# A change to a kernel

A Trainium2 kernel in Tile. Each change is traced through the code before it is run; then its result is given, and at the end why.

## The inputs

From the reference program:

~~~python
D_MODEL = 1024
BATCH = 1
SEQ = 256
DEPTH = 2
ATT_HEADS = 8
ATT_HEAD_DIM = 64
ATT_WIDTH = ATT_HEADS * ATT_HEAD_DIM
MOBA_BLOCK = 256
MOBA_TOPK = 3
MOBA_Q_CHUNK = 32
RET_HEADS = 4
RET_HEAD_DIM = 128
RET_WIDTH = RET_HEADS * RET_HEAD_DIM
RET_CHUNK = 128
ROPE_BASE = 10000.0
IN_PROJ_WIDTH = 3 * ATT_WIDTH + 4 * RET_WIDTH
D_FF = 2816
N_EXPERTS = 8
TOP_K = 2
EXPERT_D_FF = 2816
MOE_GROUP = 128
EPS = 1e-6
kernel_name = "hymba_moba_retnet_moe_adaln"
_drawn_inputs = setup_inputs
def setup_inputs(seed: int = 0) -> dict:
    key = jax.random.key(seed)
    ks = jax.random.split(key, 20)
    n_dense = (DEPTH + 1) // 2
    n_moe = DEPTH // 2
    D = D_MODEL
    def nrm(k, shape, scale):
        return jax.random.normal(k, shape, jnp.float32) * scale
    return {
        "x": nrm(ks[0], (BATCH, SEQ, D), 1.0),
        "c": nrm(ks[1], (BATCH, D), 1.0),
        "norm_mix_g": 1.0 + nrm(ks[2], (DEPTH, D), 0.05),
        "norm_ffn_g": 1.0 + nrm(ks[3], (DEPTH, D), 0.05),
        "ada_w": nrm(ks[4], (DEPTH, D, 6 * D), 0.5 * D ** -0.5),
        "ada_b": nrm(ks[5], (DEPTH, 6 * D), 0.02),
        "w_in": nrm(ks[6], (DEPTH, D, IN_PROJ_WIDTH), D ** -0.5),
        "w_out": nrm(ks[7], (DEPTH, ATT_WIDTH + RET_WIDTH, D), (ATT_WIDTH + RET_WIDTH) ** -0.5),
        "att_out_g": 1.0 + nrm(ks[8], (DEPTH, ATT_WIDTH), 0.05),
        "ret_out_g": 1.0 + nrm(ks[9], (DEPTH, RET_WIDTH), 0.05),
        "ffn_w_gate": nrm(ks[10], (n_dense, D, D_FF), D ** -0.5),
        "ffn_w_up": nrm(ks[11], (n_dense, D, D_FF), D ** -0.5),
        "ffn_w_down": nrm(ks[12], (n_dense, D_FF, D), D_FF ** -0.5),
        "router_w": nrm(ks[13], (n_moe, D, N_EXPERTS), D ** -0.5),
        "moe_w_gate": nrm(ks[14], (n_moe, N_EXPERTS, D, EXPERT_D_FF), D ** -0.5),
        "moe_w_up": nrm(ks[15], (n_moe, N_EXPERTS, D, EXPERT_D_FF), D ** -0.5),
        "moe_w_down": nrm(ks[16], (n_moe, N_EXPERTS, EXPERT_D_FF, D), EXPERT_D_FF ** -0.5),
        "final_norm_g": 1.0 + nrm(ks[17], (D,), 0.05),
    }
def setup_inputs(seed=0):
    import zlib
    import numpy as np
    out = dict(_drawn_inputs(seed))
    spreads = {}
    factors = {'ret_out_g': 3.415, 'att_out_g': 3.289, 'norm_ffn_g': 3.251}
    for name, (base, spread) in spreads.items():
        noise = np.random.default_rng([zlib.crc32(name.encode()), seed]).standard_normal(out[name].shape)
        drawn = base * np.exp(spread * noise) if base else spread * noise
        out[name] = __import__('jax').numpy.asarray(drawn.astype(out[name].dtype))
    for name, factor in factors.items():
        out[name] = (out[name] * factor).astype(out[name].dtype)
    return out
~~~

## The kernel

This version passes the check below. Parts that the changes do not touch are left out, as marked.

~~~python
import math
from contextlib import ExitStack
import numpy as np
import concourse.bass as bass
import concourse.tile as tile
from concourse import mybir
from concourse._compat import with_exitstack
F32 = mybir.dt.float32
F32R = mybir.dt.float32r
BF = mybir.dt.bfloat16
I32 = mybir.dt.int32
U32 = mybir.dt.uint32
AF = mybir.ActivationFunctionType
OP = mybir.AluOpType
AX = mybir.AxisListType
D = 1024
KD = 8
NF = 11
NE = 8
EPS = 1e-6
RAW_BUFS = 5
SH1, SC1, G1, SH2, SC2, G2 = range(6)
IN_COLS = {"q_a": 0, "k_a": 512, "v_a": 1024, "q_r": 1536, "k_r": 2048, "v_r": 2560, "g_r": 3072}
IN_ORDER = ("v_a", "v_r", "q_a", "k_a", "q_r", "k_r", "g_r")
def _interleave(pe, ada):
    out, j = [], 0
    for i, u in enumerate(pe):
        out.append(u)
        while j < len(ada) and (j + 1) * len(pe) <= (i + 1) * len(ada):
            out.append(ada[j])
            j += 1
    return out + ada[j:]
def unit_list():
    def ada(l, *vs):
        return [("ada", l, v, u) for v in vs for u in range(4)]
    def w_in(l, order=IN_ORDER):
        us = []
        for n in order:
            kind = "qk" if n in ("q_a", "k_a") else "in"
            us += [(kind, l, IN_COLS[n], h) for h in range(2)]
        return us
    def swiglu(e):
        us = [("gu", e, 0, 0), ("gu", e, 0, 1)]
        for c in range(NF):
            if c + 1 < NF:
                us += [("gu", e, c + 1, 0), ("gu", e, c + 1, 1)]
            us.append(("dn", e, c, 0))
        return us
    def w_out(l):
        return [("out", l, p, n) for p in range(2) for n in range(2)]
    us = []
    for j in range(4):
        us += [("ada0", 0, 0, j), ("ada0", 0, 1, j), ("vq", 0, 0, j)]
        if j % 2:
            us.append(("in", 0, IN_COLS["k_a"], j // 2))
    us += _interleave(w_in(0, ("v_r", "q_r", "k_r", "g_r")), ada(0, G1, SH2))
    a, wo = ada(0, SC2), w_out(0)
    us += wo[:1] + a[:2] + wo[1:2] + a[2:] + wo[2:]
    us += _interleave(swiglu(-1), ada(0, G2) + ada(1, SH1, SC1, G1, SH2, SC2))
    us += _interleave(w_in(1), ada(1, G2)) + w_out(1)
    for e in range(NE):
        us += swiglu(e)
    return us
UNITS = unit_list()
N_MAIN = len(UNITS)
C_C, C_NMG, C_NFG, C_AG, C_RG, C_RW, C_AB = 0, 8, 24, 40, 48, 56, 120
N_COLS = 216
K_ID, K_COS, K_SIN, K_DM, K_TRI, K_IOTA, K_I8, K_FOLD = 0, 128, 384, 640, 1664, 1792, 1920, 1928
N_K = K_FOLD + 64
# ... lines 70 to 81 left out
):
    nc = tc.nc
    V, S, PE, PL = nc.vector, nc.scalar, nc.tensor, nc.gpsimd
    cst = ctx.enter_context(tc.tile_pool(name="cst", bufs=1))
    sb = ctx.enter_context(tc.tile_pool(name="sb", bufs=1))
    pp = ctx.enter_context(tc.tile_pool(name="pp", bufs=1, space=bass.MemoryType.PSUM))
    ctx.enter_context(tc.manual_schedule())
    def big(tag, shape, dt=F32, bufs=1):
        return sb.tile(shape, dt, tag=tag, name=tag, bufs=bufs)
    def small(n, tag, bufs=2, dt=F32):
        return sb.tile([128, n], dt, tag=tag, name=tag, bufs=bufs)
    class Ring:
        def __init__(self, tiles):
            self.tiles, self.i = tiles, 0
        def __call__(self):
            t = self.tiles[self.i % len(self.tiles)]
            self.i += 1
            return t
    def pool_bank():
        return pp.tile([128, 512], F32, tag="mm", name="mm", bufs=4)
    src = {"mm": pool_bank}
    def bank(tag="mm"):
        if tag == "mm":
            return src["mm"]()
        return pp.tile([128, 512], F32, tag=tag, name=tag, bufs=1)
    raws = [cst.tile([128, 2048], F32, name=f"raw{i}") for i in range(RAW_BUFS)]
    his = [cst.tile([128, 2048], F32R, name=f"hi{i}") for i in range(3)]
    los = [cst.tile([128, 2048], F32R, name=f"lo{i}") for i in range(3)]
    acc_t, acc_done = {}, []
    class Stream:
        dma = split = part = ready = used = held = 0
        def copy(self):
            o = Stream()
            o.__dict__.update(self.__dict__)
            return o
        def load(self):
            if self.dma < N_MAIN:
                nc.sync.dma_start(raws[self.dma % RAW_BUFS], w[self.dma])
                self.dma += 1
        def can_step(self):
            if self.split >= N_MAIN:
                return False
            return UNITS[self.split][0].startswith("ada") or self.ready < self.used + 3 - self.held
        def step(self):
            u = UNITS[self.split]
            t = raws[self.split % RAW_BUFS]
            p = self.part
            last = 1
            if u[0] == "ada":
                _, l, v, q = u
                if q == 0 and p == 0:
                    acc_t[l, v] = big("acc", [128, D], F32, 2)
                    if v in (G1, G2):
                        gates[l, v] = big("gate", [128, D], F32, 2)
                        nc.scalar.dma_start(gates[l, v], bass.AP(tensor=ada_b.tensor,
                                                                 offset=ada_b.offset + (6 * l + v) * D,
                                                                 ap=[[0, 128], [1, D]]))
                mul_acc(acc_t[l, v], t[:, p * D:(p + 1) * D], 2 * q + p)
                if q == 3 and p == 1:
                    acc_done.append((l, v, self.used + 2))
            elif u[0] == "ada0":
                _, _, h, j = u
                mul_acc(acc_t[j], t[:, p * 512:(p + 1) * 512], 4 * h + p)
                last = 3
            else:
                c = slice(p * D, (p + 1) * D)
                hi, lo = his[self.ready % 3][:, c], los[self.ready % 3][:, c]
                S.activation(hi, t[:, c], AF.Copy)
                V.tensor_tensor(lo, t[:, c], hi.bitcast(F32), OP.subtract)
                self.ready += p
            self.part += 1
            if p == last:
                self.part = 0
                self.split += 1
                self.load()
        def get(self, n=1):
            self.held = 0
            while self.ready < self.used + n:
                self.step()
            us = [(his[(self.used + i) % 3], los[(self.used + i) % 3]) for i in range(n)]
            self.used += n
            self.held = n
            return us
    cur = {"st": Stream()}
    def get(n=1):
        us = cur["st"].get(n)
        return us if n > 1 else us[0]
    def pump(n=1, free=0):
        st = cur["st"]
        st.held -= free
        if n and st.ready <= st.used and st.held < 2:
            n += 1
        for _ in range(n):
            if st.can_step():
                st.step()
    def mul_acc(a, wt, k):
        if k == 0:
            V.tensor_scalar(a, wt, csilu[:, 0:1], None, op0=OP.mult)
        else:
            V.scalar_tensor_tensor(a, wt, csilu[:, k:k + 1], a, op0=OP.mult, op1=OP.add)
    xs = cst.tile([128, 2, D], F32)
    ct = cst.tile([128, N_COLS], F32)
    kt = cst.tile([128, N_K], F32)
    kbt = cst.tile([128, 256], BF)
    S.dma_start(ct, cols)
    S.dma_start(kt[:, 0:128], kf[:, 0:128])
    xr = x.rearrange("(t p) d -> p t d", p=128)
    for t in range(2):
        nc.sync.dma_start(xs[:, t], xr[:, t])
    for _ in range(RAW_BUFS):
        cur["st"].load()
    ident = kt[:, K_ID:K_ID + 128]
    cosb = kt[:, K_COS:K_COS + 256].rearrange("p (t c) -> p t c", t=2)
    sinb = kt[:, K_SIN:K_SIN + 256].rearrange("p (t c) -> p t c", t=2)
    dmask = kt[:, K_DM:K_DM + 1024].rearrange("p (h c) -> p h c", h=4)
    tri = kt[:, K_TRI:K_TRI + 128]
    iota = kt[:, K_IOTA:K_IOTA + 128]
    iota8 = kt[:, K_I8:K_I8 + 8]
    fold = kt[:, K_FOLD:K_FOLD + 64]
    identb = kbt[:, 0:128]
    cmask = kbt[:, 128:256]
    ones = cst.tile([128, 128], F32)
    PL.memset(ones, 1.0)
    mhalf = cst.tile([128, 8], F32)
    PL.memset(mhalf, -0.5)
    for p in range(2):
        a = big("acc", [128, D], F32, 2)
        for q in range(2):
            acc_t[2 * p + q] = a[:, 512 * q:512 * q + 512]
    csilu = cst.tile([128, 8], F32)
    S.activation(csilu, ct[:, C_C:C_C + 8], AF.Silu)
    gates = {}
    ab = {(l, i): cst.tile([128, 16], F32, name=f"ab{l}{i}") for l in range(2) for i in range(2)}
    def bias_cols(l, v, ps, k0, k1):
        t = ab[l, 0 if v < 3 else 1]
        b0 = C_AB + 48 * l + 8 * v
        bias = ct[:, b0 + k0:b0 + k1]
        if v in (SH1, SH2):
            V.tensor_tensor(t[:, 8 + k0:8 + k1], ps, bias, OP.add)
        else:
            g0 = (C_NMG if v == SC1 else C_NFG) + 8 * l
            V.scalar_tensor_tensor(t[:, k0:k1], ps, 1.0, bias, op0=OP.add, op1=OP.add)
            V.tensor_tensor(t[:, k0:k1], t[:, k0:k1], ct[:, g0 + k0:g0 + k1], OP.mult)
    def red_cols(l, v, tag="mm"):
        a = acc_t[l, v]
        ps = bank(tag)
        for k in range(KD):
            PE.matmul(ps[:, k:k + 1], a[:, k * 128:(k + 1) * 128], ones[:, 0:1], start=True, stop=True)
        bias_cols(l, v, ps[:, 0:8], 0, 8)
    def red_gate(l, v, tag="mm"):
        a, g = acc_t[l, v], gates[l, v]
        for n in range(2):
            c = slice(n * 512, (n + 1) * 512)
            ps = bank(tag)
            PE.matmul(ps, ones, a[:, c], start=True, stop=True)
            V.tensor_tensor(g[:, c], ps, g[:, c], OP.add)
    def flush_acc(now=False, tag="mm"):
        while acc_done and (now or acc_done[0][2] <= cur["st"].used):
            l, v, _ = acc_done.pop(0)
            (red_gate if v in (G1, G2) else red_cols)(l, v, tag)
            if (l, v) == (1, SC2):
                router_prep()
    def rstd(ss, n, width):
        v = small(8, "rv", 4)
        r = small(8, "rr", 4)
        V.tensor_scalar(v[:, :n], ss[:, :n], 1.0 / width, EPS, op0=OP.mult, op1=OP.add)
        PL.tensor_tensor(r[:, :n], v[:, :n], mhalf[:, :n], op=OP.pow)
        return r
    def x_rstd(t):
        ss = small(3, "ss", 4)
        for n in range(2):
            j = big("wp", [128, 512], F32, 4)
            S.activation(j, xs[:, t, n * 512:(n + 1) * 512], AF.Square, accum_out=ss[:, n:n + 1])
        V.tensor_tensor(ss[:, 2:3], ss[:, 0:1], ss[:, 1:2], OP.add)
        return rstd(ss[:, 2:3], 1, D)
    def x_scale(t, r, eng=None):
        xn = []
        for b in range(2):
            xb = big("wf", [128, 512], F32, 3)
            src_x = xs[:, t, b * 512:(b + 1) * 512]
            if eng is S:
                S.activation(xb, src_x, AF.Copy, scale=r[:, 0:1])
            else:
                V.tensor_scalar(xb, src_x, r[:, 0:1], None, op0=OP.mult)
            xn.append(xb)
        return xn
    def x_transpose(t, xn):
        bs = []
        for b in range(2):
            ps = bank(("da", "db", "dc", "dd")[2 * t + b])
            for k in range(4):
                PE.transpose(ps[:, k * 128:(k + 1) * 128], xn[b][:, k * 128:(k + 1) * 128], ident)
            bs.append(ps)
        return bs
    def split_store(hf, hi, lo):
        V.tensor_copy(hi, hf)
        V.tensor_tensor(lo, hf, hi.bitcast(F32), OP.subtract)
    def norm_affine(bs, t, key, hh, hl):
        a = ab[key]
        for b in range(2):
            hf = big("wp", [128, 4, 128], F32, 4)
            for k in range(4):
                kk = 4 * b + k
                S.activation(hf[:, k, :], bs[b][:, k * 128:(k + 1) * 128], AF.Identity,
                             bias=a[:, 8 + kk:9 + kk], scale=a[:, kk:kk + 1])
            sl = (slice(None), slice(4 * b, 4 * b + 4), slice(t * 128, (t + 1) * 128))
            split_store(hf, hh[sl], hl[sl])
    def mm3(ps, xh, xl, wh, wl, first, last):
        PE.matmul(ps, xh, wh, start=first, stop=False)
        PE.matmul(ps, xh, wl, start=False, stop=False)
        PE.matmul(ps, xl, wh, start=False, stop=last)
    def cut(u, k):
        return u[0].rearrange("p (k n) -> p k n", k=k), u[1].rearrange("p (k n) -> p k n", k=k)
    fills = []
    def tick(n=1):
        if fills:
            f = fills.pop(0)
            if f is not None:
                f()
        pump(n)
    def hT_pair(tag_h="H", tag_l="L"):
        return big(tag_h, [128, 8, 256], F32R), big(tag_l, [128, 8, 256], F32R)
    def residual(t, n, ps, g):
        c = slice(n * 512, (n + 1) * 512)
        tmp = big("wp", [128, 512], F32, 4)
        V.tensor_tensor(tmp, ps, g[:, c], OP.mult)
        V.tensor_tensor(xs[:, t, c], xs[:, t, c], tmp, OP.add)
    def mixer(l, hh, hl, begin, after):
        def tok(t, k):
            return hh[:, k, t * 128:(t + 1) * 128], hl[:, k, t * 128:(t + 1) * 128]
        def tok_unit(ps, u, half, t):
            wh, wl = cut(u, 4)
            for kk in range(4):
                k = 4 * half + kk
                xh, xl = tok(t, k)
                mm3(ps[t], xh, xl, wh[:, kk], wl[:, kk], k == 0, k == 7)
                if kk % 2:
                    tick()
        def tok_chunk(ps=None, halves=(0, 1)):
            ps = ps or [bank(), bank()]
            for half in halves:
                u = get()
                for t in range(2):
                    tok_unit(ps, u, half, t)
                flush_acc()
            return ps
        def tr_evac(dst, m0, ps, scale):
            S.activation(dst[:, m0:m0 + 2, :], ps.rearrange("p (m n) -> p m n", m=2), AF.Copy, scale=scale)
        def tr_mm(o, wh, wl, c, k, kk, skip=False):
            PE.matmul(o, wh[:, kk, c], hh[:, k, :], start=k == 0 and not skip, stop=False, skip_group_check=True)
            PE.matmul(o, wl[:, kk, c], hh[:, k, :], start=False, stop=False, skip_group_check=True)
            PE.matmul(o, wh[:, kk, c], hl[:, k, :], start=False, stop=k == 7, skip_group_check=True)
        def tr_chunk(dst, scale):
            for half in range(2):
# ... lines 336 to 343 left out
                tr_evac(dst, 2 * half, ps, scale)
                flush_acc()
        u1 = big("U1", [128, 2, 2, 512])
        va, oa = u1[:, 0], u1[:, 1]
        u0 = big("U0", [128, 2, 4, 256])
        qT, kT = u0[:, 0], u0[:, 1]
        def put(dst, ps, func=AF.Copy):
            for t in range(2):
                S.activation(dst[:, t], ps[t], func)
        if l == 0:
            pv = [bank("da"), bank("db")]
            pq = [bank("dc"), bank("dd")]
            pk = [bank(), bank()]
            for j in range(4):
                u = begin(j)
                wh, wl = cut(u, 2)
                for part in range(3):
                    wp = (wh, wl, wh)[part]
                    for kk in range(2):
                        k = 2 * j + kk
                        for t in range(2):
                            PE.matmul(pv[t], tok(t, k)[part // 2], wp[:, kk, 0:512],
                                      start=k == 0 and part == 0, stop=k == 7 and part == 2)
                for m in range(4):
                    for kk in range(2):
# ... lines 369 to 371 left out
                if j % 2 == 0:
                    mid0(j)
                else:
                    u = get()
                    wh, wl = cut(u, 4)
                    for m in range(4):
                        for kk in range(4):
                            k = 2 * (j - 1) + kk
                            tr_mm(pk[m // 2][:, (m % 2) * 256:(m % 2) * 256 + 256], wh, wl,
                                  slice(m * 128, (m + 1) * 128), k, kk, skip=m % 2 == 1)
                        if m == 1 and kk == 3:
                            mid0(j)
            put(va, pv)
# ... lines 385 to 420 left out
        def att_t(h):
            ps = bank(("dc", "dd")[h % 2])
            p = Pt.pop(h)
            for b in range(3):
                PE.transpose(ps[:, b * 128:(b + 1) * 128], p[:, b * 128:(b + 1) * 128], ident)
            pT = big("fh", [128, 384], F32, 2)
            S.activation(pT, ps[:, 0:384], AF.Copy)
            TPt[h] = (ps, pT)
        def att_pv(h):
            ps, pT = TPt.pop(h)
            vs = slice(h * 64, (h + 1) * 64)
            PE.matmul(ps[:, 384:448], pT[:, 0:128], va[:, 0, vs], start=True, stop=True)
            PE.matmul(ps[:, 448:512], pT[:, 128:256], va[:, 0, vs], start=True, stop=False)
            PE.matmul(ps[:, 448:512], pT[:, 256:384], va[:, 1, vs], start=False, stop=True)
            V.reciprocal(rs[:, h:h + 9:8], sums[:, h:h + 9:8])
            for t in range(2):
                i = 8 * t + h
                S.activation(oa[:, t, vs], ps[:, 384 + 64 * t:448 + 64 * t], AF.Copy, scale=rs[:, i:i + 1])
        def att_step(i):
            def f():
                if i < 8:
                    att_s(i)
                if 0 <= i - 2 < 8:
                    att_t(i - 2)
                if 0 <= i - 3 < 8:
                    att_pv(i - 3)
            return f
        u4 = {}
        def att_norm():
            ss = small(2, "ssa", 1)
            for t in range(2):
                j = big("wp", [128, 512], F32, 4)
                S.activation(j, oa[:, t, :], AF.Square, accum_out=ss[:, t:t + 1])
            r = rstd(ss, 2, 512)
            for t in range(2):
                V.tensor_scalar(oa[:, t, :], oa[:, t, :], r[:, t:t + 1], None, op0=OP.mult)
        def head_out(srct, t, ps, hi, lo, g0):
            for k in range(4):
                PE.transpose(ps[:, k * 128:(k + 1) * 128], srct[:, t, k * 128:(k + 1) * 128], ident)
            hf = big("wp", [128, 4, 128], F32, 4)
            for k in range(4):
                S.activation(hf[:, k, :], ps[:, k * 128:(k + 1) * 128], AF.Copy, scale=ct[:, g0 + k:g0 + k + 1])
            split_store(hf, hi[:, :, t * 128:(t + 1) * 128], lo[:, :, t * 128:(t + 1) * 128])
        def att_out(t):
            def f():
                if t == 0:
                    u4["a"] = big("U4", [128, 2, 4, 256], F32R)
                o = u4["a"]
                head_out(oa, t, bank(("dc", "dd")[t]), o[:, 0], o[:, 1], C_AG + 4 * l)
            return f
        att = [att_step(i) for i in range(11)] + [att_norm, None, None, att_out(0), att_out(1)]
        def rotary(dst, ps):
            put(dst, ps)
            for t in range(2):
                d4 = dst[:, t].rearrange("p (h c) -> p h c", h=4)
                tmp = big("wp", [128, 4, 128], F32, 4)
                V.tensor_tensor(tmp[:, :, 0:64], d4[:, :, 64:128],
                                sinb[:, t, None, 0:64].to_broadcast([128, 4, 64]), OP.mult)
                V.tensor_tensor(tmp[:, :, 64:128], d4[:, :, 0:64],
                                sinb[:, t, None, 64:128].to_broadcast([128, 4, 64]), OP.mult)
                V.tensor_tensor(d4, d4, cosb[:, t, None, :].to_broadcast([128, 4, 128]), OP.mult)
                V.tensor_tensor(d4, d4, tmp, OP.add)
        rT, sT, inn = {}, {}, {}
        def ret_t(h):
            ps = bank(("da", "db")[h % 2])
            c = slice(h * 128, (h + 1) * 128)
            for i, (s, t) in enumerate(((qr, 0), (qr, 1), (kr, 0), (kr, 1))):
                PE.transpose(ps[:, i * 128:(i + 1) * 128], s[:, t, c], ident)
            r = big("wp", [128, 512], F32, 4)
            S.activation(r, ps, AF.Copy)
            rT[h] = r
        def ret_s(h):
            ps = bank(("dc", "dd")[h % 2])
            r = rT.pop(h)
            PE.matmul(ps[:, 0:256], r[:, 256:384], r[:, 0:256], start=True, stop=True)
            PE.matmul(ps[:, 256:384], r[:, 384:512], r[:, 128:256], start=True, stop=True)
            s = big("fl" if h < 2 else "wf", [128, 384], F32, 2 if h < 2 else 3)
            V.tensor_tensor(s[:, 0:256], ps[:, 0:256], dmask[:, h, :], OP.mult)
            V.tensor_tensor(s[:, 256:384], ps[:, 256:384], dmask[:, h, 0:128], OP.mult)
            sT[h] = s
        def ret_step(i):
            def f():
                if i < 4:
                    ret_t(i)
                if 0 <= i - 1 < 4:
                    ret_s(i - 1)
            return f
        def ret_inner(h):
            if h == 0:
                inn[0], inn[1] = bank("da"), bank("db")
            s = sT.pop(h)
            c = slice(h * 128, (h + 1) * 128)
            PE.matmul(inn[0][:, c], s[:, 0:128], vr[:, 0, c], start=True, stop=True)
            PE.matmul(inn[1][:, c], s[:, 128:256], vr[:, 0, c], start=True, stop=False)
            PE.matmul(inn[1][:, c], s[:, 256:384], vr[:, 1, c], start=False, stop=True)
        rr = {}
        def ret_stats():
            ss = small(8, "ssr", 1)
            for t in range(2):
                j = big("wp", [128, 512], F32, 4)
                for h in range(4):
                    c = slice(h * 128, (h + 1) * 128)
                    S.activation(j[:, c], inn[t][:, c], AF.Square, accum_out=ss[:, 4 * t + h:4 * t + h + 1])
            rr[0] = rstd(ss, 8, 128)
        def ret_mult(t):
            for h in range(4):
                c = slice(h * 128, (h + 1) * 128)
                V.scalar_tensor_tensor(orr[:, t, c], inn[t][:, c], rr[0][:, 4 * t + h:4 * t + h + 1], gr[:, t, c],
                                       op0=OP.mult, op1=OP.mult)
        def ret_out(t):
            if t == 0:
                u4["r"] = big("U0", [128, 2, 4, 256], F32R)
            o = u4["r"]
            head_out(orr, t, bank(("dc", "dd")[t]), o[:, 0], o[:, 1], C_RG + 4 * l)
        att = [None, None] + att
        if l == 0:
            fills.extend(att)
            put(vr, tok_chunk())
        else:
            put(vr, tok_chunk(first, (1,)))
            tr_chunk(qT, 0.125)
            tr_chunk(kT, 1.0)
            fills.extend(att)
        u2 = big("U2", [128, 2, 2, 512])
        qr, kr = u2[:, 0], u2[:, 1]
        orr = qr
        rotary(qr, tok_chunk())
        rotary(kr, tok_chunk())
        fills.extend(ret_step(i) for i in range(5))
        fills.extend([lambda: (ret_inner(0), ret_inner(1)), lambda: (ret_inner(2), ret_inner(3)), ret_stats])
        put(gr, tok_chunk(), AF.Silu)
        pw = {(t, n): bank() for n in range(2) for t in range(2)}
        def out_unit(t, n, o, u, first, last, f=None):
            wh, wl = cut(u, 4)
            c = slice(t * 128, (t + 1) * 128)
            for k in range(4):
                mm3(pw[t, n], o[:, 0, k, c], o[:, 1, k, c], wh[:, k], wl[:, k], first and k == 0, last and k == 3)
                if f is not None and k % 2:
                    f()
        while len(fills) > 4:
            tick()
        ua = get()
        for t in range(2):
            out_unit(t, 0, u4["a"], ua, True, False, tick)
        while fills:
            tick()
        flush_acc(True)
        ub = get()
        g = gates[l, G1]
        ret_mult(0)
        ret_mult(1)
        out_unit(0, 1, u4["a"], ub, True, False)
        ret_out(0)
        out_unit(1, 1, u4["a"], ub, True, False)
        uc, ud = get(2)
        ret_out(1)
        flush_acc(True, "db")
        out_unit(0, 0, u4["r"], uc, False, True)
        residual(0, 0, pw[0, 0], g)
        out_unit(0, 1, u4["r"], ud, False, True)
        residual(0, 1, pw[0, 1], g)
        after(0)
        out_unit(1, 0, u4["r"], uc, False, True)
        after(1)
        pump(2, 1)
        residual(1, 0, pw[1, 0], g)
        out_unit(1, 1, u4["r"], ud, False, True)
        residual(1, 1, pw[1, 1], g)
        after(2)
        pump(2, 1)
    class Norm:
        def __init__(self, key):
            self.key, self.r, self.b, self.h = key, {}, {}, None
        def stats(self, t, eng=None):
            self.r[t] = x_scale(t, x_rstd(t), eng)
        def trans(self, t):
            self.b[t] = x_transpose(t, self.r[t])
        def affine(self, t):
            if self.h is None:
                self.h = hT_pair()
            norm_affine(self.b[t], t, self.key, *self.h)
        def after(self, i):
            if i == 0:
                self.stats(0)
            elif i == 1:
                self.trans(0)
                self.affine(0)
            else:
                self.stats(1)
        def late(self, i):
            if i == 1:
                self.trans(1)
                self.affine(1)
        def tok(self, t):
            hh, hl = self.h
            c = slice(t * 128, (t + 1) * 128)
            return hh[:, :, c], hl[:, :, c]
    def gu_pass(ps, xh, xl, u, half):
        wh, wl = cut(u, 4)
        for kk in range(4):
            k = 4 * half + kk
            mm3(ps, xh[:, k], xl[:, k], wh[:, kk], wl[:, kk], k == 0, k == 7)
            if kk % 2:
                pump()
# ... lines 625 to 630 left out
    def gu_evac(ps):
        f = ring["wf"]()
        S.activation(f[:, 0:256], ps[:, 0:256], AF.Silu)
        V.tensor_tensor(f[:, 256:512], f[:, 0:256], ps[:, 256:512], OP.mult)
        return f
    def gu_trans(fs):
        n = len(fs)
        ps = bank()
        p4 = ps[:, :256 * n].rearrange("p (k t c) -> p k t c", k=2, t=n)
        for t, f in enumerate(fs):
            for k in range(2):
                PE.transpose(p4[:, k, t, :], f[:, 256 + k * 128:384 + k * 128], ident)
# ... lines 643 to 647 left out
    def down_mm(dn, fh, fl, u, c):
        wh, wl = cut(u, 2)
        for j in range(2):
            ns = slice(j * 512, (j + 1) * 512)
            for k in range(2):
                mm3(dn[j], fh[:, k], fl[:, k], wh[:, k, ns], wl[:, k, ns], c == 0 and k == 0, c == NF - 1 and k == 1)
            pump()
    def dense_ffn(nm, after):
        dn = [[bank("da"), bank("db")], [bank("dc"), bank("dd")]]
        fs, ft = {}, {}
        def evac(c, pss):
            fs[c] = [gu_evac(ps) for ps in pss]
        def gu(c, pss, halves):
            for half in halves:
                u = get()
                for t in range(2):
                    gu_pass(pss[t], *nm.tok(t), u, half)
                    if half == 1 and c == NF - 1:
                        fs.setdefault(c, []).append(gu_evac(pss[t]))
                if half == halves[0]:
                    ft[c - 1] = gu_trans(fs.pop(c - 1))
                flush_acc()
            if c < NF - 1:
                evac(c, pss)
        def down(c, t, u):
            if t is not None and c == NF - 1:
                fh, fl = ft[c, t]
                down_mm(dn[t], fh[:, :, 0], fl[:, :, 0], u, c)
            else:
                fh, fl = ft[c]
                for tt in range(2) if t is None else (t,):
                    down_mm(dn[tt], fh[:, :, tt], fl[:, :, tt], u, c)
        us = get(3)
        p0, p1 = [bank(), bank()], [bank(), bank()]
        for t in range(2):
            for half in range(2):
                gu_pass(p0[t], *nm.tok(t), us[half], half)
            fs.setdefault(0, []).append(gu_evac(p0[t]))
            if t == 0:
                nm.late(1)
            gu_pass(p1[t], *nm.tok(t), us[2], 0)
        pump(2, 3)
        gu(1, p1, (1,))
        down(0, None, get())
        for c in range(1, NF - 2):
            gu(c + 1, [bank(), bank()], (0, 1))
            down(c, None, get())
            flush_acc()
        gu(NF - 1, [bank(), bank()], (0, 1))
        c = NF - 1
        flush_acc(True)
        u9, u10 = get(2)
        g = gates[0, G2]
        for t in range(2):
            ft[c, t] = gu_trans([fs[c][t]])
            down(c - 1, t, u9)
            if t == 1:
                pump(2, 1)
                after(1)
            down(c, t, u10)
            residual(t, 0, dn[t][0], g)
            residual(t, 1, dn[t][1], g)
            after(0 if t == 0 else 2)
    rp = {}
    def router_prep():
        a = ab[1, 1]
        rw = ct[:, C_RW:C_RW + 64].rearrange("p (k e) -> p k e", e=8)
        aw = cst.tile([128, 8, 8], F32, name="aw")
        V.tensor_tensor(aw, rw, a[:, 0:8, None].to_broadcast([128, 8, 8]), OP.mult)
        ps = bank()
        for k in range(8):
            PE.matmul(ps[:, 0:8], a[:, 8 + k:9 + k].to_broadcast([128, 128]), rw[:, k, :], start=k == 0, stop=k == 7)
        bw = cst.tile([128, 8], F32, name="bw")
        V.tensor_copy(bw, ps[:, 0:8])
        rp["aw"], rp["bw"] = aw, bw
    hh, hl = hT_pair()
    xT = big("U4", [128, 8, 256])
    hf0 = big("wp", [128, 2, 256], F32, 4)
    def ada0(j):
        st = cur["st"]
        while st.split <= UNITS.index(("ada0", 0, 1, j)):
            st.step()
    def red0(j):
        ps = bank()
        for i in range(4):
            PE.matmul(ps[:, i:i + 1], acc_t[j][:, i * 128:(i + 1) * 128], ones[:, 0:1], start=True, stop=True)
        bias_cols(0, SH1, ps[:, 0:2], 2 * j, 2 * j + 2)
        bias_cols(0, SC1, ps[:, 2:4], 2 * j, 2 * j + 2)
    def begin0(j):
        a = ab[0, 0]
        if j == 0:
            nm = Norm((0, 0))
            for t in range(2):
                nm.stats(t, S)
            for t in range(2):
                nm.trans(t)
                for b in range(2):
                    S.activation(xT[:, 4 * b:4 * b + 4, t * 128:(t + 1) * 128],
                                 nm.b[t][b].rearrange("p (k c) -> p k c", k=4), AF.Copy)
            ada0(0)
            red0(0)
        u = get()
        for k in range(2 * j, 2 * j + 2):
            ac, bc = a[:, k:k + 1], a[:, 8 + k:9 + k]
            S.activation(hh[:, k], xT[:, k], AF.Identity, bias=bc, scale=ac)
            V.tensor_scalar(hf0[:, k % 2], xT[:, k], ac, bc, op0=OP.mult, op1=OP.add)
        k = slice(2 * j, 2 * j + 2)
        V.tensor_tensor(hl[:, k], hf0, hh[:, k].bitcast(F32), OP.subtract)
        return u
    def mid0(j):
        if j < 3:
            ada0(j + 1)
            red0(j + 1)
        if j == 2:
            S.dma_start(kt[:, 128:N_K], kf[:, 128:N_K])
            S.dma_start(kbt, kb)
    nm = Norm((0, 1))
    mixer(0, hh, hl, begin0, nm.after)
    nm1 = Norm((1, 0))
    dense_ffn(nm, nm1.after)
    xnh, xnl, xt1 = {}, {}, {}
    rt = cst.tile([128, 96], F32)
    lg, m8, msk = rt[:, 0:16], rt[:, 16:32], rt[:, 32:48]
    idf, wts, tw, pos = rt[:, 48:52], rt[:, 52:60], rt[:, 60:76], rt[:, 76:92]
    idx = cst.tile([128, 16], U32)
    sel = cst.tile([128, 2, 2, 8], F32)
    rmo = {}
    def moe_stats(t):
        rmo[t] = x_rstd(t)
    def moe_logits(t):
        if t == 0:
            xt1["t"] = big("H", [128, 8, 256])
        xT = xt1["t"]
        for b in range(2):
            ps = bank(("da", "db", "dc", "dd")[2 * t + b])
            for k in range(4):
                kk = 4 * b + k
                PE.transpose(ps[:, k * 128:(k + 1) * 128], xs[:, t, kk * 128:(kk + 1) * 128], ident)
            S.activation(xT[:, 4 * b:4 * b + 4, t * 128:(t + 1) * 128], ps.rearrange("p (k c) -> p k c", k=4), AF.Copy)
        ps = bank("dc" if t == 0 else "da")
        for k in range(8):
            PE.matmul(ps[:, 0:8], xT[:, k, t * 128:(t + 1) * 128], rp["aw"][:, k, :], start=k == 0, stop=k == 7)
        s = slice(8 * t, 8 * t + 8)
        V.scalar_tensor_tensor(lg[:, s], ps[:, 0:8], rmo[t][:, 0:1], rp["bw"], op0=OP.mult, op1=OP.add)
        V.max(m8[:, s], lg[:, s])
        V.max_index(idx[:, s], m8[:, s], lg[:, s])
        V.tensor_copy(idf[:, 2 * t:2 * t + 2], idx[:, 8 * t:8 * t + 2])
        for j in range(2):
            V.tensor_scalar(sel[:, t, j], iota8, idf[:, 2 * t + j:2 * t + j + 1], None, op0=OP.is_equal)
        V.tensor_tensor(msk[:, s], sel[:, t, 0], sel[:, t, 1], OP.add)
    def moe_xn(t):
        if t == 0:
            xnh[0] = big("U1", [128, 2, D], F32R)
            xnl[0] = big("U3", [128, 2, D], F32R)
        S.activation(xnh[0][:, t], xs[:, t], AF.Copy, scale=rmo[t][:, 0:1])
        V.scalar_tensor_tensor(xnl[0][:, t], xs[:, t], rmo[t][:, 0:1], xnh[0][:, t].bitcast(F32),
                               op0=OP.mult, op1=OP.subtract)
    def moe_after(i):
        if i == 0:
            moe_stats(0)
        elif i == 1:
            moe_logits(0)
        else:
            moe_stats(1)
            moe_xn(0)
# ... lines 813 to 823 left out
    cnt = cst.tile([128, 1], F32)
    cnti = cst.tile([128, 9], I32)
    V.tensor_copy(cnti[:, 0:8], ps[:, 16:24])
    V.tensor_reduce(cnt, ps[:, 16:24], AX.X, OP.max)
    V.tensor_copy(cnti[:, 8:9], cnt)
    dns = [[bank("da"), bank("db")], [bank("dc"), bank("dd")]]
    src["mm"] = Ring([pool_bank() for _ in range(4)])
    ring["wf"] = Ring([big("wf", [128, 512], F32, 3) for _ in range(3)])
    ring["fh"] = Ring([big("fh", [128, 512], F32R, 2) for _ in range(2)])
# ... lines 833 to 847 left out
    for o in ohp:
        PL.tensor_copy(o[:, 0, 0:1], ones[:, 0:1])
    for t in src["mm"].tiles + dns[0] + dns[1]:
        V.memset(t[:, 0:1], 0.0)
    def onehots(p):
        o = ohp[p % 2]
        for t in range(2):
            for i in range(2):
                c = 8 * t + 2 * p + i
                V.tensor_scalar(o[:, t, i * 128:(i + 1) * 128], iota, pos[:, c:c + 1], msk[:, c:c + 1],
                                op0=OP.is_equal, op1=OP.mult)
    def gather_mm(r, k, o0, o1):
        c = slice(k * 128, (k + 1) * 128)
        PE.matmul(r, xnh[:, 0, c], o0, start=True, stop=False)
        PE.matmul(r, xnl[:, 0, c], o0, start=False, stop=False)
        PE.matmul(r, xnh[:, 1, c], o1, start=False, stop=False)
        PE.matmul(r, xnl[:, 1, c], o1, start=False, stop=True)
# ... lines 865 to 876 left out
    def softmax2():
        V.tensor_tensor(wts[:, 0:2], m8[:, 1:16:8], m8[:, 0:16:8], OP.subtract)
        S.activation(wts[:, 2:4], wts[:, 0:2], AF.Exp)
        V.tensor_scalar(wts[:, 4:6], wts[:, 2:4], 1.0, None, op0=OP.add)
        V.reciprocal(wts[:, 6:8], wts[:, 4:6])
        V.tensor_tensor(wts[:, 2:4], wts[:, 2:4], wts[:, 6:8], OP.mult)
        for t in range(2):
            s = slice(8 * t, 8 * t + 8)
            V.tensor_scalar(tw[:, s], sel[:, t, 0], wts[:, 6 + t:7 + t], None, op0=OP.mult)
            V.scalar_tensor_tensor(tw[:, s], sel[:, t, 1], wts[:, 2 + t:3 + t], tw[:, s],
                                   op0=OP.mult, op1=OP.add)
    onehots(0)
    for b in range(4):
        gather(0, b)
    softmax2()
    def y_evac(dn):
        for j in range(2):
            c = slice(j * 512, (j + 1) * 512)
            S.activation(ys[0][:, c], dn[j], AF.Copy)
            V.tensor_tensor(ys[1][:, c], dn[j], ys[0][:, c].bitcast(F32), OP.subtract)
    def slot_trans(o0, o1):
        ps = bank()
        PE.transpose(ps[:, 0:128], o0.bitcast(F32), ident)
        PE.transpose(ps[:, 128:256], o1.bitcast(F32), ident)
        S.activation(oTs, ps[:, 0:256], AF.Copy)
    def expert_slots(e):
        o = ohp[(e // 2) % 2]
        i = slice((e % 2) * 128, (e % 2) * 128 + 128)
        slot_trans(o[:, 0, i], o[:, 1, i])
    def combine(e, t, n):
        ps = bank()
        c = slice(n * 512, (n + 1) * 512)
        ts = slice(t * 128, (t + 1) * 128)
        PE.matmul(ps, oTs[:, ts], ys[0][:, c], start=True, stop=False)
        PE.matmul(ps, oTs[:, ts], ys[1][:, c], start=False, stop=True)
        i = 8 * t + e
        V.scalar_tensor_tensor(facc[:, t, c], ps, tw[:, i:i + 1], facc[:, t, c], op0=OP.mult, op1=OP.add)
    oo = ring["fl"].tiles[0][:, 256:512].rearrange("p (t c) -> p t c", t=2)
    fo = Ring([f[:, 256:512].rearrange("p (k c) -> p k c", k=2) for f in ring["fh"].tiles])
    def over_slots(e, base):
        for t in range(2):
            c = 8 * t + e
            p1 = rt[:, 92 + t:93 + t]
            V.tensor_scalar(p1, pos[:, c:c + 1], -float(base), None, op0=OP.add)
            for i in range(2):
                V.tensor_scalar(oo[:, t, i * 64:(i + 1) * 64], iota[:, 0:64], p1, msk[:, c:c + 1],
                                op0=OP.is_equal, op1=OP.mult)
    def over_gather(b):
        ps = bank()
        hf = ring["wp"]()[:, 0:256].rearrange("p (k c) -> p k c", k=4)
        for j in range(4):
            gather_mm(ps[:, j * 64:(j + 1) * 64], 4 * b + j, oo[:, 0, 0:64], oo[:, 1, 0:64])
        for j in range(4):
            k = 4 * b + j
            S.activation(hf[:, j], ps[:, j * 64:(j + 1) * 64], AF.Identity,
                         bias=a2[:, 8 + k:9 + k], scale=a2[:, k:k + 1])
        split_store(hf, xo[:, 4 * b:4 * b + 4, 0:64], xo[:, 4 * b:4 * b + 4, 64:128])
    def over_gu(ps, u, half):
        wh, wl = cut(u, 4)
        for kk in range(4):
            k = 4 * half + kk
            PE.matmul(ps, xo[:, k], wh[:, kk], start=k == 0, stop=False)
            PE.matmul(ps, xo[:, k], wl[:, kk], start=False, stop=k == 7)
    def over_evac(ps):
        f = ring["wp"]()
        S.activation(f, ps, AF.Copy)
        return f
    def over_trans(f):
        ps = bank()
        for i in range(4):
            PE.matmul(ps[:, i * 64:(i + 1) * 64], f[:, i * 128:(i + 1) * 128], fold, start=True, stop=True)
        s = ring["wf"]()
        S.activation(s[:, 0:128], ps[:, 0:128], AF.Silu)
        V.tensor_tensor(s[:, 128:256], s[:, 0:128], ps[:, 128:256], OP.mult)
        f2 = fo()
        split_store(s[:, 128:256].rearrange("p (k c) -> p k c", k=2), f2[:, :, 0:64], f2[:, :, 64:128])
        return f2
    def over_down(dn, f2, u, c):
        wh, wl = cut(u, 2)
        for j in range(2):
            ns = slice(j * 512, (j + 1) * 512)
            for k in range(2):
                PE.matmul(dn[j], f2[:, k], wh[:, k, ns], start=c == 0 and k == 0, stop=False)
                PE.matmul(dn[j], f2[:, k], wl[:, k, ns], start=False, stop=c == NF - 1 and k == 1)
    def expert(e, over):
        hh, hl = xgp[(e // 2) % 2]
# ... lines 963 to 965 left out
        if e:
            fills.append(lambda: (y_evac(do), expert_slots(e - 1)))
            fills.append(None)
            for t in range(2):
                for n in range(2):
                    fills.append(lambda t=t, n=n: combine(e - 1, t, n))
        if e % 2 == 1 and e < NE - 1:
            p = e // 2 + 1
            fills.extend([] if over else [None] * 8)
            fills.append(lambda: onehots(p))
            for b in range(4):
                fills.append(lambda b=b: gather(p, b))
        if over:
            tick(0)
# ... lines 980 to 983 left out
        def gu(c):
            ps = bank()
            po = bank() if over else None
            for half in range(2):
                u = get()
                gu_pass(ps, xh, xl, u, half)
                if half == 0 and c - 1 in fs:
                    ft[c - 1] = gu_trans([fs.pop(c - 1)])
                if over:
                    over_gu(po, u, half)
                    if half == 0 and c - 1 in os:
                        ot[c - 1] = over_trans(os.pop(c - 1))
                else:
                    tick(0)
            fs[c] = gu_evac(ps)
            if over:
                os[c] = over_evac(po)
        gu(0)
        for c in range(NF):
            if c + 1 < NF:
                gu(c + 1)
            if c in fs:
                ft[c] = gu_trans([fs.pop(c)])
            if c in os:
                ot[c] = over_trans(os.pop(c))
            u = get()
            fh, fl = ft.pop(c)
            down_mm(dn, fh[:, :, 0], fl[:, :, 0], u, c)
            if over:
                over_down(do, ot.pop(c), u, c)
            tick(0)
        while fills:
            tick(0)
        if over:
            y_evac(do)
            slot_trans(oo[:, 0], oo[:, 1])
            for t in range(2):
                for n in range(2):
                    combine(e, t, n)
    for e in range(NE):
        n_e = nc.values_load(cnti[0:1, e:e + 1], min_val=0, max_val=256)
        keep = cur["st"]
        with tc.If(n_e > 128, preferred_fallthrough_block=False) as cmp:
            cur["st"] = keep.copy()
            expert(e, True)
        with cmp.Else():
            cur["st"] = keep
            expert(e, False)
    y_evac(dns[(NE - 1) % 2])
    expert_slots(NE - 1)
    for t in range(2):
        for n in range(2):
            combine(NE - 1, t, n)
    over = nc.values_load(cnti[0:1, 8:9], min_val=0, max_val=256)
    with tc.If(over > 192):
        first = N_MAIN - NE * 33
        n_raw = [0]
        for e in range(NE):
            over_slots(e, 192)
            for b in range(2):
                over_gather(b)
            dn = dns[0]
            def raw(kind, c, h):
                i = UNITS.index((kind, e, c, h), first)
                t = raws[n_raw[0] % RAW_BUFS]
                j = n_raw[0] % 3
                n_raw[0] += 1
                nc.sync.dma_start(t, w[i])
                S.activation(his[j], t, AF.Copy)
                V.tensor_tensor(los[j], t, his[j].bitcast(F32), OP.subtract)
                return his[j], los[j]
            for c in range(NF):
                ps = bank()
# ... lines 1057 to 1066 left out
    S.dma_start(fg, bass.AP(tensor=final_g.tensor, offset=final_g.offset, ap=[[0, 128], [1, D]]))
    g = gates[1, G2]
    xo2 = big("L", [128, 2, D])
    for t in range(2):
        V.tensor_tensor(facc[:, t], facc[:, t], g, OP.mult)
        V.tensor_tensor(xs[:, t], xs[:, t], facc[:, t], OP.add)
        ss = small(3, "ss", 4)
        S.activation(xo2[:, t], xs[:, t], AF.Square, accum_out=ss[:, 0:1])
        r = rstd(ss, 1, D)
        V.scalar_tensor_tensor(xo2[:, t], xs[:, t], r[:, 0:1], fg, op0=OP.mult, op1=OP.mult)
        nc.sync.dma_start(out[t * 128:(t + 1) * 128, :], xo2[:, t])
def pack_weights(inputs):
    ada, w_in, w_out = inputs["ada_w"], inputs["w_in"], inputs["w_out"]
    res = np.empty((len(UNITS), 128, 2048), np.float32)
    for i, (kind, a, b, c) in enumerate(UNITS):
        if kind == "ada":
            blk = ada[a, 256 * c:256 * c + 256, b * D:(b + 1) * D].reshape(2, 128, D)
        elif kind == "ada0":
            rows = slice(512 * b, 512 * b + 512)
            d = res[i].reshape(128, 4, 2, 256)
            for j, v in enumerate((SH1, SC1)):
                c0 = v * D + 256 * c
                d[:, :, j] = ada[0, rows, c0:c0 + 256].reshape(4, 128, 256).transpose(1, 0, 2)
            continue
        elif kind == "vq":
            rows = slice(256 * c, 256 * c + 256)
            d = res[i].reshape(128, 2, 2, 512)
            for j, n in enumerate(("v_a", "q_a")):
                d[:, :, j] = w_in[a, rows, IN_COLS[n]:IN_COLS[n] + 512].reshape(2, 128, 512).transpose(1, 0, 2)
            continue
        elif kind == "in":
            blk = w_in[a, 512 * c:512 * c + 512, b:b + 512].reshape(4, 128, 512)
        elif kind == "qk":
            blk = w_in[a, :, b + 256 * c:b + 256 * c + 256].reshape(8, 128, 256)
        elif kind == "out":
            blk = w_out[a, 512 * b:512 * b + 512, 512 * c:512 * c + 512].reshape(4, 128, 512)
        else:
            if a < 0:
                wg, wu, wd = (inputs["ffn_w_" + n][0] for n in ("gate", "up", "down"))
            else:
                wg, wu, wd = (inputs["moe_w_" + n][0, a] for n in ("gate", "up", "down"))
            if kind == "gu":
# ... lines 1109 to 1119 left out
    def put(c, a):
        res[:, c:c + a.size // 128] = a.reshape(-1, 128).T
# ... lines 1122 to 1154 left out
def kernel(**inputs):
    import concourse.bacc as bacc
    from concourse.bass_utils import run_bass_kernel_spmd
    inputs = {k: np.asarray(v) for k, v in inputs.items()}
    nc = bacc.Bacc("TRN2", target_bir_lowering=False, num_devices=1)
# ... lines 1160 to 1169 left out
    args = [nc.dram_tensor(n, a.shape, mybir.dt.from_np(a.dtype), kind="ExternalInput").ap()
            for n, a in arrays.items()]
    args.append(nc.dram_tensor("out_0_dram", (256, D), F32, kind="ExternalOutput").ap())
# ... lines 1173 to 1177 left out
~~~

## The check

Each version is built for the chip and then run in the instruction-level simulator with its race detector on. The run must end, and the outputs must be finite and agree with the reference within bounds. A version can fail by a data race, a semaphore race, a deadlock, NaN or inf, wrong values, a read of memory that it has not written, or a refusal by the build. The simulator fills memory that was never written with NaN and refuses most reads of bytes that still belong to an earlier tile. Tile gives a tile its slot at its first write; tiles of one tag take their slots in the order in which the code first writes them, while other ready work may be reordered; a deadlock over slots is found when the kernel is built.

## Change 1, to the kernel above

~~~diff
--- before.py
+++ after.py
@@ -1,3 +1,4 @@
+import copy
 import math
 from contextlib import ExitStack
 import numpy as np
@@ -108,24 +109,36 @@
     his = [cst.tile([128, 2048], F32R, name=f"hi{i}") for i in range(3)]
     los = [cst.tile([128, 2048], F32R, name=f"lo{i}") for i in range(3)]
     acc_t, acc_done = {}, []
+    ada_ok = {(0, G1), (0, G2)}
     class Stream:
-        dma = split = part = ready = used = held = 0
+        def __init__(self):
+            self.dma = self.ready = self.used = self.held = 0
+            self.free, self.slot = list(range(RAW_BUFS)), {}
+            self.todo = {a: [i for i, u in enumerate(UNITS) if u[0].startswith("ada") == a] for a in (False, True)}
+            self.part = {False: 0, True: 0}
         def copy(self):
-            o = Stream()
-            o.__dict__.update(self.__dict__)
-            return o
+            return copy.deepcopy(self)
         def load(self):
-            if self.dma < N_MAIN:
-                nc.sync.dma_start(raws[self.dma % RAW_BUFS], w[self.dma])
+            while self.free and self.dma < N_MAIN:
+                self.slot[self.dma] = self.free.pop(0)
+                nc.sync.dma_start(raws[self.slot[self.dma]], w[self.dma])
                 self.dma += 1
-        def can_step(self):
-            if self.split >= N_MAIN:
+        def ada_next(self):
+            return UNITS[self.todo[True][0]]
+        def can_ada(self):
+            if not self.todo[True] or self.todo[True][0] >= self.dma:
                 return False
-            return UNITS[self.split][0].startswith("ada") or self.ready < self.used + 3 - self.held
-        def step(self):
-            u = UNITS[self.split]
-            t = raws[self.split % RAW_BUFS]
-            p = self.part
+            k, l, v, q = self.ada_next()
+            if k == "ada" and q == 0 and self.part[True] == 0:
+                return len(acc_done) < 2 and (v not in (G1, G2) or (l, v) in ada_ok)
+            return True
+        def can_pe(self):
+            return bool(self.todo[False]) and self.todo[False][0] < self.dma and self.ready < self.used + 3 - self.held
+        def step(self, ada):
+            i = self.todo[ada][0]
+            u = UNITS[i]
+            t = raws[self.slot[i]]
+            p = self.part[ada]
             last = 1
             if u[0] == "ada":
                 _, l, v, q = u
@@ -149,15 +162,15 @@
                 S.activation(hi, t[:, c], AF.Copy)
                 V.tensor_tensor(lo, t[:, c], hi.bitcast(F32), OP.subtract)
                 self.ready += p
-            self.part += 1
+            self.part[ada] = (p + 1) % (last + 1)
             if p == last:
-                self.part = 0
-                self.split += 1
+                self.todo[ada].pop(0)
+                self.free.append(self.slot.pop(i))
                 self.load()
         def get(self, n=1):
             self.held = 0
             while self.ready < self.used + n:
-                self.step()
+                self.step(self.todo[False][0] >= self.dma)
             us = [(his[(self.used + i) % 3], los[(self.used + i) % 3]) for i in range(n)]
             self.used += n
             self.held = n
@@ -172,8 +185,12 @@
         if n and st.ready <= st.used and st.held < 2:
             n += 1
         for _ in range(n):
-            if st.can_step():
-                st.step()
+            if st.can_pe() and (st.ready <= st.used + 1 or st.part[False] or not st.can_ada()):
+                st.step(False)
+            elif st.can_ada():
+                st.step(True)
+            elif st.can_pe():
+                st.step(False)
     def mul_acc(a, wt, k):
         if k == 0:
             V.tensor_scalar(a, wt, csilu[:, 0:1], None, op0=OP.mult)
@@ -188,8 +205,7 @@
     xr = x.rearrange("(t p) d -> p t d", p=128)
     for t in range(2):
         nc.sync.dma_start(xs[:, t], xr[:, t])
-    for _ in range(RAW_BUFS):
-        cur["st"].load()
+    cur["st"].load()
     ident = kt[:, K_ID:K_ID + 128]
     cosb = kt[:, K_COS:K_COS + 256].rearrange("p (t c) -> p t c", t=2)
     sinb = kt[:, K_SIN:K_SIN + 256].rearrange("p (t c) -> p t c", t=2)
@@ -725,8 +741,8 @@
     hf0 = big("wp", [128, 2, 256], F32, 4)
     def ada0(j):
         st = cur["st"]
-        while st.split <= UNITS.index(("ada0", 0, 1, j)):
-            st.step()
+        while st.todo[True][0] <= UNITS.index(("ada0", 0, 1, j)):
+            st.step(True)
     def red0(j):
         ps = bank()
         for i in range(4):
@@ -764,7 +780,9 @@
     nm = Norm((0, 1))
     mixer(0, hh, hl, begin0, nm.after)
     nm1 = Norm((1, 0))
+    ada_ok.add((1, G1))
     dense_ffn(nm, nm1.after)
+    ada_ok.add((1, G2))
     xnh, xnl, xt1 = {}, {}, {}
     rt = cst.tile([128, 96], F32)
     lg, m8, msk = rt[:, 0:16], rt[:, 16:32], rt[:, 32:48]
@@ -1026,9 +1044,11 @@
         with tc.If(n_e > 128, preferred_fallthrough_block=False) as cmp:
             cur["st"] = keep.copy()
             expert(e, True)
+            over_st = cur["st"]
         with cmp.Else():
             cur["st"] = keep
             expert(e, False)
+        assert over_st.__dict__ == keep.__dict__
     y_evac(dns[(NE - 1) % 2])
     expert_slots(NE - 1)
     for t in range(2):
~~~

### Trace

1. Hunks in order.
   - `import copy` adds a module name.
   - `ada_ok` and the `Stream` body: the single counter `split` becomes two work lists, `todo[False]` (PE units) and `todo[True]` (ada units). `slot` and `free` map units to the five `raws`. Gates cover the `acc` tag (bufs=2) and the `gate` tag (bufs=2).
   - End of `step` and `get`: the raw slot is freed, and `get` steps PE units unless the next one is not loaded.
   - `pump`: prefers PE while `st.ready <= st.used + 1` or a PE unit is half split, otherwise ada.
   - Initial load: one `load()` fills all five slots.
   - `ada0`: walks `todo[True]`.
   - `ada_ok.add` around `dense_ffn`.
   - An assert after the `If`/`Else`.

2. Names. Inside `def copy(self)` the name `copy` resolves to the module, since a method name is not in scope there. `deepcopy` copies ints, lists and dicts. `st.free` (list) and the `free` parameter of `pump` are different names. This closes.

3. Start. `load()` puts units 0..4 in slots 0..4. Unit order: 0, 1 ada0; 2 vq; 3, 4 ada0; 5 vq; 6 k_a; 7, 8 ada0; 9 vq; 10, 11 ada0; 12 vq; 13 k_a. Is any unit stepped before it is loaded? `ada0(0)` steps 0 and 1, loading 5 and 6. `get` takes 2 and loads 7. `ada0(1)` takes 3 and 4 and loads 8 and 9. `get` takes 5 and 6 and loads 10 and 11. `ada0(2)` takes 7 and 8; `get` takes 9; `ada0(3)` takes 10 and 11; then 12 and 13. Each index is in `slot` when used. At the end used = ready = 6 and units 14..18 are loaded. Lines 369 to 371 are left out; no printed line there pumps.

4. `raws` and `his`. `free.append(self.slot.pop(i))` comes after the last part has read the raw, and Tile orders the reload after that read. `his[self.ready % 3]` still advances only with PE units, in list order, so consumers match.

5. Does every ada vector still finish before its consumer? The old `step` was in order, so `get` of a later PE unit forced every earlier ada unit. The new `get` runs `self.step(self.todo[False][0] >= self.dma)`, which skips ada units whenever the PE unit is loaded. That ordering is gone, so the pump counts decide.

6. Mixer 0 units: 14 vr0, 15 G1q0, 16 vr1, 17 G1q1, 18 qr0, 19 G1q2, 20 qr1, 21 G1q3, 22 kr0, 23 SH2q0, 24 kr1, 25 SH2q1, 26 gr0, 27 SH2q2, 28 gr1, 29 SH2q3, 30 out, 31 SC2q0, 32 SC2q1, 33 out, 34 SC2q2, 35 SC2q3, 36 out, 37 out, then 38 gu.

7. Each `tok_unit` pair gives four ticks.
   - vr0 (used 7): the first tick has `st.ready <= st.used`, so five steps run: four PE and one ada (G1q0 part 0).
   - From then on ready = used + 1 after each `get`; two ticks split one PE unit and two do ada steps.
   - vr1: G1q0 ends, G1q1 part 0. qr0: G1q2 part 0. qr1: G1q3 part 0.
   - kr0 (used 11): G1 finishes, `acc_done` gets (0, G1, 13), SH2q0 part 0.
   - kr1: SH2q1 part 0. gr0 (used 13): SH2q2 part 0, and G1 is flushed. gr1 (used 14): SH2q3 part 0.
   - Now ready = 16, dma = 36, and the slots hold 29, 31, 32, 34, 35: all ada.

8. Fills in layer 0: 18 att entries against 16 ticks in vr and qr; two more go in kr; the 8 retention entries go in gr's 8 ticks. So `while len(fills) > 4` adds no tick.

9. Output projection.
   - `ua = get()` gives used 15. `out_unit(t, 0, ..., tick)` gives four ticks. Tick 1: unit 36 is not loaded, so SH2q3 part 1 ends SH2 and loads 36. Ticks 2 and 3 split unit 36 (ready 17). Tick 4 does SC2q0 part 0.
   - `flush_acc(True)` finds only SH2.
   - `ub = get()` gives used 16 with no steps. The following `out_unit` calls pass no `f`, so nothing pumps.
   - `uc, ud = get(2)` needs ready 18. Unit 37 is loaded (dma = 38), so the two forced steps are PE steps.
   - `flush_acc(True, "db")` finds `acc_done` empty. SC2 has had one of its eight half-unit steps.

10. Who reads SC2 next? `after(1)` is `nm.after(1)`, which runs `self.trans(0)` and `self.affine(0)`. `norm_affine` takes `a = ab[(0, 1)]` and issues `scale=a[:, kk:kk + 1]` for kk 0..7. Columns 0..7 of that tile are written only by `bias_cols(0, SC2, ...)`, in `V.scalar_tensor_tensor(t[:, k0:k1], ...)`. Columns 8..15 are written by SH2, so the tile has a slot, but its scale columns have no writer before this read. The tile is a `cst` tile of its own name, with no earlier contents.

11. Could unseen lines supply the missing steps? Seven more ada steps are needed before `after(1)`. Lines 385 to 420 are partly unseen (`att_s` among them); no printed line between gr1 and `after(1)` supplies them, and extra pumps far earlier would be required. The finding stands on the printed calls.

12. Token tile 1. The two `pump(2, 1)` calls give five steps, of which only the last is ada (SC2q0 part 1). In `dense_ffn` four pumps of the first `gu_pass` pair finish 32 and 34, then `nm.late(1)` reads the same columns while unit 35 is still pending. Both halves of `hh` are affected. SC2 reaches `acc_done` only afterwards, with threshold 23, and is flushed within the dense block.

13. Does the build stop earlier? Acc slots: SC2 pending plus (0, G2) in progress makes two; `len(acc_done) < 2` holds back the third until a flush. Dense units bring 24 ada units over 33 PE units at two spare steps per PE unit, so the backlog shrinks and five blocked ada slots do not arise. (1, G1) is allowed after mixer 0's last residual, and (1, G2) after the dense residuals, so `gate` with two slots does not cycle. This closes.

14. The assert. In `expert`, `tick(0)` is `pump(0)` and takes no step, and `over_gu` and `over_down` contain no pump, so both branches run the same `get`/`pump` sequence over PE units in the printed lines. `over_st.__dict__ == keep.__dict__` should hold; lines 963 to 965 and 980 to 983 are left out.

15. Weighing. The build appears to complete. The first fault met is the ScalarE read of `ab[(0, 1)][:, 0:8]` before its only writer has been issued, on every schedule, because program order itself puts the write later. The Trainium skill states that an ACTIVATE computes `func(scale * in + bias)`, so NaN in the unwritten scale would reach `hf` at once. Forecast: failure as a read of never-written memory, with NaN as its visible form.

Verdict before the run: it reads memory that it has not written, or goes out of bounds (chance of passing: 7 in 100).

### Result

The version read memory that it had not written, or went out of bounds.

~~~text
RuntimeError: Attempt to read data for sbuf tensor ab01_99 (id: 27) accessed memory that's uninitialized
~~~

## Trying a fix

Step 10 found this fault: `ab01_99` is `ab[(0, 1)]`, whose scale columns 0 to 7 `norm_affine` reads before `bias_cols(0, SC2, ...)`. A repair must finish the ada vectors due at each consumer; the dense block and layer 1 lack the same guarantee.

~~~diff
--- before.py
+++ after.py
@@ -258,4 +258,12 @@
             if (l, v) == (1, SC2):
                 router_prep()
+    def finish(l, v, tag="mm"):
+        st = cur["st"]
+        end = UNITS.index(("ada", l, v, 3))
+        while st.todo[True] and st.todo[True][0] <= end:
+            if not st.can_ada():
+                flush_acc(True, tag)
+            st.step(True)
+        flush_acc(True, tag)
     def rstd(ss, n, width):
         v = small(8, "rv", 4)
@@ -581,5 +589,5 @@
         while fills:
             tick()
-        flush_acc(True)
+        finish(l, G2 if l else SH2)
         ub = get()
         g = gates[l, G1]
@@ -591,5 +599,5 @@
         uc, ud = get(2)
         ret_out(1)
-        flush_acc(True, "db")
+        finish(l, SC2, "db")
         out_unit(0, 0, u4["r"], uc, False, True)
         residual(0, 0, pw[0, 0], g)
@@ -712,5 +720,5 @@
         gu(NF - 1, [bank(), bank()], (0, 1))
         c = NF - 1
-        flush_acc(True)
+        finish(1, SC1)
         u9, u10 = get(2)
         g = gates[0, G2]
~~~

After `get(2)` the raws hold all four SC2 units, so `finish` takes the seven missing steps and reduces SC2 in bank `db` before `after(1)`. The dense call covers the gate and SC1; the layer 1 call covers the router and last gate while two `mm` banks are free. The new risk is a forced ada step or router reduction in an unseen place that cannot get a slot; the printed order speaks against it. Chance of passing: 80 in 100.

The patched version passed the check.

The run confirms the patched version as a whole, in the simulator and not on a chip; it tests no hunk alone. It cures the fault: SC2's columns now get their writer before `after(1)`. What it gives up is spreading SC2's remaining steps over later pumps; both work lists stay. The forecast's fear of a forced step or a router reduction without a slot did not come true. No further place to mend shows in the printed lines.

## Why change 1 failed

The rule comes from the check: an ACTIVATE's read of a `scale` in SBUF bytes that no instruction has written is refused. Before the change `step` walked `UNITS` in order, so `get(2)` for the last two output units could not return before SC2 had been stepped through to its end, and `flush_acc(True, "db")` then reduced it. On a chip (not run) the program order in the code also puts the write after the read, so ScalarE would scale by leftover SBUF bytes: harm.

The trace in hindsight. The forecast of the trace was right. Step 9 decided it, with step 10 naming the reader; both hold on a recount.

Step 15, "with NaN as its visible form", is false: the run stopped at the read itself.

Step 12's further early read, `nm.late(1)`, is the same fault and is absent from the patched version, since `finish` completes SC2 first. Step 13's dense-block backlog rests on an average, not on a count unit by unit; the failing run settles only that the build gave a program. Steps 3, 11 and 14 rest partly on left-out lines.

To carry over. When one in-order work list is split into independently advanced lists, find each result that was ready only because a later item of the other list forced it, and count whether its last step still precedes its first reader.
